# A change to a kernel

A Trainium2 kernel in raw Bass. Each change is traced through the code before it is run; then its result is given, and at the end why.

## The inputs

From the reference program:

~~~python
D_MODEL = 1024
BATCH = 1
SEQ = 512
DEPTH = 2
N_META = 16
BLOCK_Q = 128
N_HEADS_SB = 8
N_HEADS_FOX = 8
HEAD_DIM = D_MODEL // (N_HEADS_SB + N_HEADS_FOX)
D_SB = N_HEADS_SB * HEAD_DIM
D_FOX = N_HEADS_FOX * HEAD_DIM
D_IN_ATTN = 3 * D_SB + 3 * D_FOX + N_HEADS_FOX
D_FF = 2816
POOL_WINDOWS = (2, 4, 8, 16)
N_POOL_GROUPS = len(POOL_WINDOWS)
POOL_GROUP = D_MODEL // N_POOL_GROUPS
RMS_EPS = 1e-6
N_EVEN = (DEPTH + 1) // 2
N_ODD = DEPTH // 2
kernel_name = "hybrid_stickbreak_fox_pool_macaron"
_drawn_inputs = setup_inputs
def setup_inputs(seed: int = 0) -> dict:
    key = jax.random.key(seed)
    ks = jax.random.split(key, 20)
    f32 = jnp.float32
    nrm = lambda k, shp, s: jax.random.normal(k, shp, f32) * s
    return {
        "x": nrm(ks[0], (BATCH, SEQ, D_MODEL), 1.0),
        "meta_tokens": nrm(ks[1], (N_META, D_MODEL), 1.0),
        "g_ffn1": 1.0 + nrm(ks[2], (DEPTH, D_MODEL), 0.02),
        "w_ffn1_in": nrm(ks[3], (DEPTH, D_MODEL, 2 * D_FF), D_MODEL ** -0.5),
        "w_ffn1_out": nrm(ks[4], (DEPTH, D_FF, D_MODEL), D_FF ** -0.5),
        "g_mix": 1.0 + nrm(ks[5], (DEPTH, D_MODEL), 0.02),
        "g_ffn2": 1.0 + nrm(ks[6], (DEPTH, D_MODEL), 0.02),
        "w_ffn2_in": nrm(ks[7], (DEPTH, D_MODEL, 2 * D_FF), D_MODEL ** -0.5),
        "w_ffn2_out": nrm(ks[8], (DEPTH, D_FF, D_MODEL), D_FF ** -0.5),
        "w_attn_in": nrm(ks[9], (N_EVEN, D_MODEL, D_IN_ATTN), D_MODEL ** -0.5),
        "b_forget": 2.0 + nrm(ks[10], (N_EVEN, N_HEADS_FOX), 0.1),
        "w_attn_out": nrm(ks[11], (N_EVEN, D_SB + D_FOX, D_MODEL), (D_SB + D_FOX) ** -0.5),
        "w_pool": nrm(ks[12], (N_ODD, N_POOL_GROUPS, POOL_GROUP, POOL_GROUP), POOL_GROUP ** -0.5),
        "pool_scale": 1.0 + nrm(ks[13], (N_ODD, D_MODEL), 0.02),
        "g_final": 1.0 + nrm(ks[14], (D_MODEL,), 0.02),
    }
def setup_inputs(seed=0):
    import zlib
    import numpy as np
    out = dict(_drawn_inputs(seed))
    spreads = {}
    factors = {'g_ffn1': 4.646,
     'g_mix': 3.177,
     'g_ffn2': 5.957,
     'b_forget': 49.592,
     'pool_scale': 18.685,
     'g_final': 8.22}
    for name, (base, spread) in spreads.items():
        noise = np.random.default_rng([zlib.crc32(name.encode()), seed]).standard_normal(out[name].shape)
        drawn = base * np.exp(spread * noise) if base else spread * noise
        out[name] = __import__('jax').numpy.asarray(drawn.astype(out[name].dtype))
    for name, factor in factors.items():
        out[name] = (out[name] * factor).astype(out[name].dtype)
    return out
~~~

## The kernel

This version passes the check below. Parts that the changes do not touch are left out, as marked.

~~~python
import concourse.bass as bass
from concourse import mybir
from contextlib import ExitStack
import numpy as np
F32 = mybir.dt.float32
F32R = mybir.dt.float32r
ACT = mybir.ActivationFunctionType
ALU = mybir.AluOpType
AXX = mybir.AxisListType.X
P = 128
D = 1024
DK = D // P
META = 16
SEQ = 512
T = META + SEQ
HALF = T // 2
# ... lines 17 to 20 left out
OUT_BANK = [3, 0, 1, 2, 0, 1, 2, 3]
KH = DK // 2
# ... lines 23 to 28 left out
RING = 4
UNIT = 8 * P
AHEAD = 2
QT = 5
# ... lines 33 to 35 left out
G_FFN1, G_MIX, G_FFN2, G_FINAL, G_POOL = (0, 1), (2, 3), (4, 5), 6, 7
# ... lines 37 to 39 left out
        self.gain, self.which, self.layer, self.last, self.swapped = gain, which, layer, last, swapped
        self.late = n0 == 0 or last
        self.blocks = []
# ... lines 43 to 55 left out
    for at, (kind, which, layer, gain) in enumerate(order):
        ph = Phase(kind, n, t, x, s, xg, gain, which, layer, at == len(order) - 1, swapped)
# ... lines 58 to 80 left out
def trunk(nc, x, meta_tokens, g_ffn1, w_ffn1_in, w_ffn1_out, g_mix, g_ffn2, w_ffn2_in, w_ffn2_out,
          w_attn_in, b_forget, w_attn_out, w_pool, pool_scale, g_final, out):
    PHASES, UNITS = plan()
# ... lines 84 to 86 left out
    with ctx:
        def sb(name, shape, dt=F32, at=ctx):
            return at.enter_context(nc.sbuf_tensor(name, shape, dt))
        def sem(name):
            return ctx.enter_context(nc.semaphore(name))
# ... lines 92 to 96 left out
        w_hi = [sb(f"w_hi{i}", [P, UNIT], F32R) for i in range(RING)]
        w_lo = [sb(f"w_lo{i}", [P, UNIT], F32R) for i in range(RING)]
        rinv = sb("rinv", [P, T])
        sumsq = sb("sumsq", [P, T])
        gains = sb("gains", [P, 8 * DK])
        ident = sb("ident", [P, P])
        ones = sb("ones", [P, P])
# ... lines 104 to 107 left out
        eps_col = sb("eps_col", [P, 1])
        root_col = sb("root_col", [P, 8])
        rinv_col = sb("rinv_col", [P, 8])
        sq = sb("sq", [P, T])
# ... lines 112 to 128 left out
        y_out = x_in
        z_tok = sb("z_tok", [P, QT, D], F32, boot)
        y_gained = z_tok[:, :, :].rearrange("p a c -> p (a c)")
# ... lines 132 to 166 left out
        for i, at in enumerate((0, 2 * P, 5 * P, 9 * P)):
            turned_p.append(c_room[:, at:at + (i + 2) * P].rearrange("p (b q) -> p b q", q=P).bitcast(F32))
        probs = [qk_room[:, 5 * P:7 * P], spare[7], sq, qk_room[:, 0:5 * P]]
        v_flat = v_tok[:, :, :, :].rearrange("p a b c -> p (a b c)")
        fg, fg_abs, fg_sum, fg_one = (v_flat[0:NH, at:at + T] for at in (0, T, 2 * T, QT * SEQ))
# ... lines 172 to 174 left out
        psum = [ctx.enter_context(nc.psum_tensor(f"pair{i}", [P, 2, 512], F32)) for i in range(4)]
        landed = [sem(f"landed{i}") for i in range(RING)]
        hi_ready = sem("hi_ready")
        lo_ready = sem("lo_ready")
        unit_done = sem("unit_done")
        drained = sem("drained")
# ... lines 181 to 186 left out
        sq_ready = sem("sq_ready")
        sq_added = sem("sq_added")
        sums_done = sem("sums_done")
# ... lines 190 to 195 stand in the diff
        first_landed = sem("first_landed")
        rows_landed = sem("rows_landed")
        consts = sem("consts")
# ... lines 199 to 204 left out
        y_turned = sem("y_turned")
        y_apart = sem("y_apart")
        y_first = sem("y_first")
        y_second = sem("y_second")
        y_stored = sem("y_stored")
# ... lines 210 to 233 left out
        scaled = sem("scaled")
# ... lines 235 to 240 left out
        FINAL_X = PHASES[-1].x0
# ... lines 242 to 264 left out
        def halves(ph_last):
            if ph_last:
                return [(0, 0, SEQ, META)]
            return [(0, 0, HALF, 0), (1, 0, HALF, HALF)]
        def pair_of(i, last=False):
            return psum[i][:, 0, :] if last else psum[i][:, :, 0:HALF]
        def tok(ap, last=False):
# ... lines 272 to 284 left out
        def s_psum(g):
            return psum[1][:, 0, :] if g % 2 == 0 else psum[2][:, :, :].rearrange("p a b -> p (a b)")
        FIRST_S = 384
# ... lines 288 to 293 stand in the diff
            t0 = (META if ph_last else 0) + half * width(ph_last)
            return slice(t0, t0 + width(ph_last))
        def raw_pair(n):
# ... lines 297 to 306 left out
        def t_part(X, v, i, last):
            at = i * KH * HALF
            return X[v][:, :, :].rearrange("p k t -> p (k t)")[:, at:at + KH * width(last)]
# ... lines 310 to 317 left out
        TERMS = ((w_hi, 0), (w_hi, 1), (w_lo, 0))
        FFNS = [ph for ph in PHASES if ph.kind == "ffn"]
# ... lines 320 to 337 left out
        def v_bank(r):
            bank = r + 3 if r < QT else 6 + (r + 1) % 2
# ... lines 340 to 349 left out
        def stage_heads(sp, ph):
            def stage_qk(hp, e):
                rows = slice(HD * e, HD * (e + 1))
                head = 2 * hp + e
                def put(dst, src):
                    sp.dma_start(dst.bitcast(F32), src).then_inc(staged[e], 16)
# ... lines 356 to 396 left out
        def attn_pe(pe, ph, product, out_first, sums, X, A):
            def group(i, first=False):
                for j in range(4):
                    if first and j == 3:
                        pe.wait_ge(root_ready, ph.s0 + 1)
# ... lines 402 to 432 left out
            def stick_scores(hp, g):
# ... lines 434 to 439 left out
                for q in (sb_qq[e], sb_ql[e]):
                    mm = nc.tensor.matmul(z[:, 0:nq], sb_kk[e][:, k0:k0 + P], q[:, q0:T], start=q is sb_qq[e], stop=True,
                                          skip_group_check=True)
# ... lines 443 to 465 left out
            def sticks(hp, g):
# ... lines 467 to 475 left out
                if s == 0:
                    later, c0 = softplus[g % 2][:, nq:nq + META], P
                else:
                    later, c0 = stick[:, k0 + P:T], k0 + P - q0
                nc.tensor.matmul(z[:, c0:nq], neg_ones[:, :], later, start=False, stop=True,
                                 skip_group_check=True).then_inc(sticks_done, 1)
# ... lines 482 to 513 left out
            def fox_values(hp, g):
# ... lines 515 to 518 left out
                for b in range(s + 2):
                    mm = nc.tensor.matmul(o_main[rows, 1, q0 - META:q0 - META + P], head_v[e][:, 1, b, :],
                                          turned_p[s][:, b, :], start=(b == 0), stop=(b == s + 1),
                                          skip_group_check=True)
# ... lines 523 to 563 left out
        def attn_act(act, ph, split, tail, root, X, A):
# ... lines 565 to 595 left out
            def act_step(hp, g, first):
# ... lines 597 to 619 left out
                if s == 0:
                    nc.scalar.activation(first_probs[0:META, :], s_psum(g)[0:META, FIRST_S:FIRST_S + META], ACT.Exp,
                                         bias=stats[0:META, 2, 0:1], accum_out=stats[0:META, 2, 1:2]).then_inc(first_exp, 1)
# ... lines 623 to 652 left out
        def attn_dve(dve, ph, split, tail, inverse, X, A):
# ... lines 654 to 695 left out
            def dve_step(hp, g, first):
# ... lines 697 to 714 left out
                nc.vector.scalar_tensor_tensor(softplus[g % 2][:, 0:w], z_psum(g)[:, 0:w], 0.0, log1p[g % 2][:, 0:w],
                                               ALU.max, ALU.add).then_inc(sp_done, 1)
                if s > 0:
# ... lines 718 to 721 left out
                    if s == 1:
                        nc.vector.tensor_tensor(stick[:, SEQ:T], stick[:, SEQ:T], softplus[(g - 1) % 2][:, nq:nq + META],
                                                ALU.add).then_inc(stick_tail, 1)
                        dve.wait_ge(stick_tail, 2 * hp + e + 1)
                    nc.vector.tensor_tensor(stick[:, q1:T], stick[:, q1:T], softplus[(g - 1) % 2][:, 0:nq],
                                            ALU.add).then_inc(stick_ready, 1)
# ... lines 728 to 734 left out
                nc.vector.reciprocal(stats[:, g % 2, 2:3], stats[:, g % 2, 1:2]).then_inc(p_inv, 1)
                dve.wait_ge(p_inv, c + 1)
                p = probs[s][:, 0:nk]
                nc.vector.tensor_scalar(p, p, stats[:, g % 2, 2:3], None, ALU.mult).then_inc(p_done, 1)
                if s == 0:
                    dve.wait_ge(first_exp, 2 * hp + e + 1)
                    nc.vector.reciprocal(stats[0:META, 2, 2:3], stats[0:META, 2, 1:2]).then_inc(first_inv, 1)
                    dve.wait_ge(first_inv, 2 * hp + e + 1)
                    nc.vector.tensor_scalar(first_probs[0:META, :], first_probs[0:META, :], stats[0:META, 2, 2:3], None,
                                            ALU.mult).then_inc(first_p, 1)
# ... lines 745 to 747 left out
            def fox_turned(hp, g):
# ... lines 749 to 751 left out
                src = s_psum(g)
                if s == 0:
                    nc.vector.tensor_copy(first_turned[0:META, :], src[0:META, FIRST_T:FIRST_T + META])
                nc.vector.tensor_copy(turned_p[s][:, :, :],
                                      src[:, 0:(s + 2) * P].rearrange("p (b q) -> p b q", q=P)).then_inc(pt_out, 1)
# ... lines 757 to 769 left out
            with dve.Fori(0, 2) as i:
                for j in range(4):
# ... lines 772 to 776 left out
                    hm = tok(h[:, m, :])
                    nc.vector.tensor_tensor(hm, pair_of(j), hm, ALU.add).then_inc(drained, 1)
# ... lines 779 to 794 left out
        def _(sp):
# ... lines 796 to 802 left out
            def dst(j, nk, width=P):
                return raw[j][:, 0:nk * width].rearrange("p (k c) -> p k c", c=width)
            def fetch_to(n, j, nk, src, width=P, free=None):
                if not isinstance(n, int) or n >= RING:
                    sp.wait_ge(lo_ready, n - RING + 1 if free is None else free)
                sp.dma_start(dst(j, nk, width), src).then_inc(landed[j], 16)
            for ph in PHASES:
                if ph.kind == "ffn":
                    wi, wo = w_in[ph.which][ph.layer], w_out[ph.which][ph.layer]
                    for n0, t0, f0, nf, plain, pairs in ph.blocks:
# ... lines 813 to 821 left out
                        n1 = n0 + 2 * nf
                        for m in range(DK):
                            free = pairs[m // 2 - 2].n + 2 if m < RING else None
                            fetch_to(n1 + m, m % RING, nf, strip(wo, f0 * P, nf, m * P), P, free)
                elif ph.kind == "attn":
                    sp.dma_start(wf_raw[:, :, :], w_attn_in[0, :, 6 * SEQ:6 * SEQ + NH].rearrange("(k p) c -> p k c", p=P))\
# ... lines 828 to 835 left out
                            stage_heads(sp, ph)
                else:
                    for j in range(4):
# ... lines 839 to 844 stand in the diff
            sp.wait_ge(y_stored, 32 * (SEQ // P))
        def land_wait(eng, n, j):
            eng.wait_ge(landed[j], (n - j) * (16 // RING) + 16)
        @block.scalar
        def _(act):
# ... lines 850 to 854 left out
            def split(n, j):
                if isinstance(n, int) and n >= UNITS:
# ... lines 857 to 860 left out
                nc.scalar.activation(w_hi[j][:, :], raw[j][:, :], ACT.Copy).then_inc(hi_ready, 1)
            def tail(m, x1, X, gain, lo):
                v = h[:, m, lo:T]
                if gain is not None:
                    nc.scalar.activation(X[0][:, m, lo:T], v, ACT.Copy,
                                         scale=gains[:, gain * DK + m:gain * DK + m + 1] if isinstance(m, int)
                                         else gains[:, bass.ds(m + gain * DK, 1)]).then_inc(xg_hi_ready, 1)
                elif lo:
                    nc.scalar.activation(y_gained[:, m * SEQ:(m + 1) * SEQ], v, ACT.Copy,
                                         scale=gains[:, G_FINAL * DK + m:G_FINAL * DK + m + 1]).then_inc(scaled, 1)
                wait_apart(act, sq_added, x1)
                nc.scalar.activation(sq[:, lo:T], v, ACT.Square).then_inc(sq_ready, 1)
            def root(s, last):
                act.wait_ge(sums_done, s + 1)
                lo = META if last else 0
                nc.scalar.activation(tok(sq[:, :], last), pair_of(3, last), ACT.Sqrt, scale=1.0 / D,
                                     bias=eps_col[:, 0:1]).then_inc(root_ready, 1)
# ... lines 878 to 883 left out
            def t_high(ph, fi, X, i):
# ... lines 885 to 887 left out
                else:
                    act.wait_ge(unit_done, ph.blocks[0][5][0].n)
                copied(t_part(X, 0, i, ph.last), b_part(blocks_x, T_ORDER[i], ph.last)).then_inc(t_hi, 1)
            def a_high(p):
# ... lines 892 to 896 left out
                copied(w_hi[0][:, :], raw[p.n % RING]).then_inc(hi_ready, 1)
            def s23_high(p):
# ... lines 899 to 903 left out
                copied(w_hi[1][:, :], S23).then_inc(s23_hi, 1)
            def s14_high(p, prev):
# ... lines 906 to 911 left out
                copied(w_hi[2][:, :], s14(p.q)).then_inc(s14_hi, 1)
            def a22_high(p, two_before):
# ... lines 914 to 918 left out
                copied(a22(w_hi, p.q), raw_pair(p.n)[:, 3, :]).then_inc(hi_ready, 1)
# ... lines 920 to 1026 left out
            for ph in PHASES:
                X, A = B[ph.swapped], B[not ph.swapped]
                lo = META if ph.last else 0
                if ph.kind == "ffn":
                    fi = FFNS.index(ph)
                    for b, (n0, t0, f0, nf, plain, pairs) in enumerate(ph.blocks):
# ... lines 1033 to 1039 left out
                        n1 = n0 + 2 * nf
                        final = b == len(ph.blocks) - 1
# ... lines 1042 to 1044 left out
                        if not final:
                            nxt = ph.blocks[b + 1][5][0]
                            for m in range(DK - AHEAD):
                                split(n1 + m + AHEAD, (m + AHEAD) % RING)
                            a_high(nxt)
                            s23_high(nxt)
# ... lines 1051 to 1057 stand in the diff
                elif ph.kind == "attn":
                    attn_act(act, ph, split, tail, root, X, A)
                else:
                    split(ph.n0 + 3, 3)
                    act.wait_ge(sums_done, ph.s0 + 1)
                    nc.scalar.activation(root_col[:, 0:4], psum[0][:, 0, 0:4], ACT.Sqrt, scale=1.0 / D, bias=eps_col[:, 0:1])
                    nc.scalar.activation(root_col[0:META, 4:5], psum[0][0:META, 0, 4:5], ACT.Sqrt, scale=1.0 / D,
                                         bias=eps_col[0:META, 0:1]).then_inc(root_ready, 1)
                    act.wait_ge(rinv_ready, ph.s0 + 1)
                    for a in range(QT):
# ... lines 1068 to 1072 left out
                        nc.scalar.activation(z_tok[0:kn, a, 0:512], psum[z_pair(a)][0:kn, 0, :], ACT.Copy,
                                             scale=rinv_col[0:kn, a:a + 1]).then_inc(z_first, 1)
                    for ahead in range(4, 7):
                        split(ph.n0 + ahead, ahead % RING)
                    for m in range(DK):
                        if m % 2 == 0:
                            act.wait_ge(pool_added, m // 2 + 1)
# ... lines 1080 to 1094 stand in the diff
                if isinstance(n, int) and n >= UNITS:
                    return
                dve.wait_ge(hi_ready, n + 1)
                nc.vector.tensor_tensor(w_lo[j][:, :], raw[j][:, :], w_hi[j][:, :], ALU.subtract).then_inc(lo_ready, 1)
            def tail_gained(m, xg1, X, gain, lo):
                if gain is not None:
                    dve.wait_ge(xg_hi_ready, xg1 + 1)
                    g = gains[:, gain * DK + m:gain * DK + m + 1] if isinstance(m, int) else gains[:, bass.ds(m + gain * DK, 1)]
                    nc.vector.scalar_tensor_tensor(X[1][:, m, lo:T], h[:, m, lo:T], g, X[0][:, m, lo:T],
                                                   ALU.mult, ALU.subtract).then_inc(xg_ready, 1)
            def tail_sum(x1, lo):
                dve.wait_ge(sq_ready, x1 + 1)
                dve.wait_ge(sq_added, x1)
                nc.vector.tensor_tensor(sumsq[:, lo:T], sumsq[:, lo:T], sq[:, lo:T], ALU.add).then_inc(sq_added, 1)
            def tail(m, x1, xg1, X, gain, lo):
                tail_gained(m, xg1, X, gain, lo)
                tail_sum(x1, lo)
            def inverse(s, last):
                dve.wait_ge(root_ready, s + 1)
                lo = META if last else 0
                nc.vector.reciprocal(rinv[:, lo:T], sq[:, lo:T]).then_inc(rinv_ready, 1)
                nc.vector.memset(sumsq[:, :], 0.0).then_inc(zeroed, 1)
                dve.wait_ge(rinv_ready, s + 1)
                dve.wait_ge(zeroed, s + 2)
            def x_half(ph, fi, kh):
                count_ge(dve, t_lo, 4 * fi)
                w, lo = width(ph.last), META if ph.last else 0
                for kk in range(KH):
                    k = KH * kh + kk
                    g = gains[:, ph.gain_in * DK + k:ph.gain_in * DK + k + 1]
                    nc.vector.scalar_tensor_tensor(
                        blocks_x[:, 2 * kh:2 * kh + 2, kk * w:(kk + 1) * w],
                        h[:, k, lo:T].rearrange("p (a b) -> p a b", a=2), g,
                        rinv[:, lo:T].rearrange("p (a b) -> p a b", a=2), ALU.mult, ALU.mult).then_inc(x_blocks, 1)
# ... lines 1129 to 1133 left out
            def t_sum(ph, fi, i):
# ... lines 1135 to 1145 left out
                else:
                    nc.vector.tensor_tensor(blk(B21), blk(B21), blk(B22), ALU.add).then_inc(t_sums, 1)
# ... lines 1148 to 1151 left out
            def weight_sums_13(p):
# ... lines 1153 to 1157 left out
                nc.vector.tensor_tensor(s13(p.q), a[:, 0:4:3, :], a[:, 2:3, :].to_broadcast([P, 2, HALF_K]),
                                        ALU.add).then_inc(s13_done, 1)
            def weight_sum_2(p):
                dve.wait_ge(s13_done, p.s + 1)
                nc.vector.tensor_tensor(sums_w[:, 0, :], sums_w[:, 1, :], raw_pair(p.n)[:, 3, :], ALU.add).then_inc(s2_done, 1)
            def weight_sum_4(p):
                dve.wait_ge(s2_done, p.s + 1)
                nc.vector.tensor_tensor(s4(p.q), sums_w[:, 0, :], raw_pair(p.n)[:, 1, :], ALU.add).then_inc(s4_done, 1)
            def a_low(p):
                dve.wait_ge(hi_ready, p.n + 1)
                nc.vector.tensor_tensor(w_lo[0][:, :], raw[p.n % RING], w_hi[0][:, :], ALU.subtract).then_inc(lo_ready, 1)
            def a22_low(p):
                dve.wait_ge(hi_ready, p.n + 2)
                nc.vector.tensor_tensor(a22(w_lo, p.q), raw_pair(p.n)[:, 3, :], a22(w_hi, p.q),
                                        ALU.subtract).then_inc(lo_ready, 1)
            def s23_low(p):
                dve.wait_ge(s23_hi, p.s + 1)
                nc.vector.tensor_tensor(w_lo[1][:, :], S23, w_hi[1][:, :], ALU.subtract).then_inc(s23_lo, 1)
            def s14_low(p):
                dve.wait_ge(s14_hi, p.s + 1)
                nc.vector.tensor_tensor(w_lo[2][:, :], s14(p.q), w_hi[2][:, :], ALU.subtract).then_inc(s14_lo, 1)
# ... lines 1179 to 1185 left out
            def gated(p, lo):
# ... lines 1187 to 1189 left out
                nc.vector.tensor_tensor(hid[:, lo:T], hid[:, lo:T], silu[:, lo:T], ALU.mult).then_inc(hid_ready, 1)
# ... lines 1191 to 1197 left out
            def gate_out(ph, n):
                dve.wait_ge(unit_done, n + 1)
                nc.vector.tensor_tensor(tok(gate[:, :], ph.last), pair_of(n % RING, ph.last), tok(rinv[:, :], ph.last),
                                        ALU.mult).then_inc(drained, 1)
            def up_out(ph, n, t):
                dve.wait_ge(unit_done, n + 1)
                count_ge(dve, act_ready, t)
                nc.vector.tensor_tensor(tok(hid[:, :], ph.last), pair_of(n % RING, ph.last), tok(rinv[:, :], ph.last),
                                        ALU.mult).then_inc(drained, 1)
            def plain_gated(n, t, lo):
                dve.wait_ge(silu_ready, t + 1)
                dve.wait_ge(drained, n + 1)
                nc.vector.tensor_tensor(hid[:, lo:T], hid[:, lo:T], silu[:, lo:T], ALU.mult).then_inc(hid_ready, 1)
# ... lines 1211 to 1284 left out
            def pair_dve(ph, fi, X, A, pairs, p, plain, lo):
# ... lines 1286 to 1304 left out
                nc.vector.tensor_tensor(gate[:, times(ph.last, 0)], psum[1][:, p.q, 0:w], parts[:, P1_PART, 0:w],
                                        ALU.add).then_inc(c11_out, 1)
# ... lines 1307 to 1323 left out
            nc.vector.memset(sumsq[:, :], 0.0).then_inc(zeroed, 1)
            dve.wait_ge(zeroed, 1)
            dve.wait_ge(gains_t, 1)
            nc.vector.tensor_copy(gains[:, 0:2 * DK], psum[2][:, 0, 0:2 * DK]).then_inc(gains_ready, 1)
# ... lines 1328 to 1340 left out
            nc.vector.tensor_copy(gains[:, 2 * DK:8 * DK], psum[2][:, 0, 2 * DK:8 * DK]).then_inc(gains_ready, 1)
# ... lines 1342 to 1350 left out
            for ph in PHASES:
                X, A = B[ph.swapped], B[not ph.swapped]
                lo = META if ph.last else 0
                if ph.kind == "ffn":
                    fi = FFNS.index(ph)
                    for b, (n0, t0, f0, nf, plain, pairs) in enumerate(ph.blocks):
# ... lines 1357 to 1363 left out
                        n1 = n0 + 2 * nf
                        final = b == len(ph.blocks) - 1
                        if final:
                            split(n1 + AHEAD, AHEAD)
                        def add_out(m):
                            dve.wait_ge(unit_done, n1 + m + 1)
                            hm = tok(h[:, m, :], ph.last)
                            nc.vector.scalar_tensor_tensor(hm, pair_of(OUT_BANK[m], ph.last), 0.5, hm,
                                                           ALU.mult, ALU.add).then_inc(drained, 1)
                        if not final:
                            nxt = ph.blocks[b + 1][5][0]
                            for m in range(DK):
# ... lines 1376 to 1382 left out
                                    a_low(nxt)
                                    s23_low(nxt)
                                    s14_low(nxt)
# ... lines 1386 to 1392 stand in the diff
                                if m != 3 and m != 7:
                                    split(n1 + m + AHEAD + 1, (m + AHEAD + 1) % RING)
                                dve.wait_ge(drained, n1 + m + 1)
# ... lines 1396 to 1398 left out
                else:
                    split(ph.n0 + 3, 3)
                    dve.wait_ge(root_ready, ph.s0 + 1)
                    nc.vector.reciprocal(rinv_col[:, 0:4], root_col[:, 0:4])
                    nc.vector.reciprocal(rinv_col[0:META, 4:5], root_col[0:META, 4:5]).then_inc(rinv_ready, 1)
                    nc.vector.memset(sumsq[:, :], 0.0).then_inc(zeroed, 1)
                    dve.wait_ge(rinv_ready, ph.s0 + 1)
                    for a in range(QT):
# ... lines 1407 to 1411 left out
                        nc.vector.tensor_scalar(z_tok[0:kn, a, 512:D], psum[z_pair(a)][0:kn, 1, :],
                                                rinv_col[0:kn, a:a + 1], None, ALU.mult).then_inc(z_second, 1)
# ... lines 1414 to 1416 left out
                    def add_pooled(m):
                        dve.wait_ge(pool_done, m + 1)
                        nc.vector.scalar_tensor_tensor(
                            h[:, m, META:T], psum[m // 2][:, m % 2, :], gains[:, G_POOL * DK + m:G_POOL * DK + m + 1],
                            h[:, m, META:T], ALU.mult, ALU.add).then_inc(drained if m % 2 else pool_added, 1)
                    for m in range(6):
                        add_pooled(m)
                    for m in range(DK):
                        if m % 2:
                            dve.wait_ge(drained, ph.n0 + m // 2 + 1)
                        else:
                            dve.wait_ge(pool_added, m // 2 + 1)
# ... lines 1429 to 1441 stand in the diff
                pe.wait_ge(lo_ready, n + 1)
                if not isinstance(n, int) or n >= RING:
                    pe.wait_ge(drained, n - RING + 1)
                for k in range(nk):
                    if ready is not None:
                        pe.wait_ge(ready, ready0 + k + 1)
                    blk = slice(k * P, (k + 1) * P)
                    for w, v in TERMS:
                        for bank, c0, cols, t0 in halves(last):
                            mm = nc.tensor.matmul(psum[j][:, bank, c0:c0 + cols], w[j][:, blk],
                                                  rhs[v][:, k, t0:t0 + cols],
                                                  start=(k == 0 and w is w_hi and v == 0),
                                                  stop=(k == nk - 1 and w is w_lo))
                mm.then_inc(unit_done, 1)
            def out_first(n, rhs):
                pe.wait_ge(lo_ready, n + 1)
                pe.wait_ge(drained, n - RING + 1)
                for k in (0, 1, 2, 4, 5, 6, 3, 7):
                    if k == 3:
                        pe.wait_ge(o_split, 3 * NH // 2)
                    blk = slice(k * P, (k + 1) * P)
                    for w, v in TERMS:
                        for bank, c0, cols, t0 in halves(False):
                            mm = nc.tensor.matmul(psum[0][:, bank, c0:c0 + cols], w[0][:, blk], rhs[v][:, k, t0:t0 + cols],
                                                  start=(k == 0 and w is w_hi and v == 0),
                                                  stop=(k == 7 and w is w_lo))
# ... lines 1468 to 1482 left out
            def last_plain(n, j, rhs, last):
                pe.wait_ge(lo_ready, n + 1)
# ... lines 1485 to 1496 left out
            def seventh(dst, slot, c0, rhs, last, fresh):
                w_ = width(last)
                for kk in range(KH):
                    for w, v in TERMS:
                        mm = nc.tensor.matmul(dst, w[slot][:, c0 + kk * P:c0 + (kk + 1) * P],
                                              rhs[v][:, kk * w_:(kk + 1) * w_],
                                              start=(fresh and kk == 0 and w is w_hi and v == 0), stop=True,
                                              skip_group_check=True)
# ... lines 1505 to 1514 left out
            def fourth_product(ph, fi, X, p):
                if p.head == 0:
                    pe.wait_ge(t_lo, 4 * fi + T4 + 1)
                pe.wait_ge(lo_ready, p.n + 2)
# ... lines 1519 to 1521 left out
            def pair_pe(ph, fi, X, pairs, p):
                prev = pairs[p.head - 1] if p.head else None
                two = pairs[p.head - 2] if p.head >= 2 else None
                w = width(ph.last)
                y, x, z = (psum[i][:, p.q, 0:w] for i in range(3))
                pe.wait_ge(lo_ready, p.n + 1)
                if two is not None:
                    pe.wait_ge(silu_ready, two.t + 1)
# ... lines 1530 to 1533 left out
                if two is not None:
                    pe.wait_ge(c11_out, two.s + 1)
# ... lines 1536 to 1547 left out
                if two is not None:
                    pe.wait_ge(drained, two.n + 2)
                elif prev is None:
                    pe.wait_ge(t_lo, 4 * fi + T3 + 1)
                    pe.wait_ge(drained, last_in(p.n, 2) + 1)
                seventh(z, 1, HALF_K, t_operand(X, T3, ph.last), ph.last, True).then_inc(p7_done, 1)
                if prev is None:
                    pe.wait_ge(t_lo, 4 * fi + T1 + 1)
# ... lines 1556 to 1565 stand in the diff
            def pool_pe(ph, X):
                n0 = ph.n0
                def by_token(a, g):
                    t, kn = key_tile(a)
                    for k in range(2):
                        for v, w in ((0, w_hi), (0, w_lo), (1, w_hi)):
                            mm = nc.tensor.matmul(
                                psum[z_pair(a)][0:kn, g // 2, g % 2 * 2 * P:(g % 2 + 1) * 2 * P],
                                X[v][:, 2 * g + k, t:t + kn], w[g][:, k * 2 * P:(k + 1) * 2 * P],
                                start=(k == 0 and v == 0 and w is w_hi), stop=(k == 1 and v == 1))
                    return mm
                for g in range(4):
                    pe.wait_ge(lo_ready, n0 + g + 1)
# ... lines 1579 to 1585 left out
                pe.wait_ge(sq_added, ph.x0)
                for a in range(QT):
                    t, kn = key_tile(a)
                    mm = nc.tensor.matmul(psum[0][0:kn, 0, a:a + 1], sumsq[:, t:t + kn], ones[:, 0:1],
                                          start=True, stop=True)
                mm.then_inc(sums_done, 1)
                for a in range(2, QT):
                    if a == 2:
                        pe.wait_ge(drained, n0)
                    elif a == 3:
                        pe.wait_ge(root_ready, ph.s0 + 1)
# ... lines 1597 to 1606 left out
                for m in range(DK):
                    b = band[:, m * P * len(WINDOWS) // D, :]
                    for a in range(QT):
# ... lines 1610 to 1617 left out
                        c0 = max(t - META, 0)
# ... lines 1619 to 1623 left out
            def sums(s, x1, n, last):
                pe.wait_ge(sq_added, x1)
# ... lines 1626 to 1630 left out
                mm.then_inc(sums_done, 1)
# ... lines 1632 to 1655 left out
            def first_three(ph, X):
                for j in range(3):
                    pe.wait_ge(lo_ready, ph.n0 + j + 1)
                    if ph.n0 > 0:
                        pe.wait_ge(drained, ph.n0 + j - RING + 1)
                for k in range(DK):
# ... lines 1662 to 1667 left out
                    for j in range(3):
                        for w, v in ((w_hi, 0), (w_hi, 1), (w_lo, 0)):
                            for bank, c0, cols, t0 in halves(ph.last):
                                mm = nc.tensor.matmul(psum[j][:, bank, c0:c0 + cols], w[j][:, blk],
                                                      X[v][:, k, t0:t0 + cols],
                                                      start=(k == 0 and w is w_hi and v == 0),
                                                      stop=(k == DK - 1 and w is w_lo))
# ... lines 1675 to 1678 left out
            for ph in PHASES:
                X, A = B[ph.swapped], B[not ph.swapped]
                if ph.kind == "ffn":
                    fi = FFNS.index(ph)
                    for b, (n0, t0, f0, nf, plain, pairs) in enumerate(ph.blocks):
                        if plain:
                            first_three(ph, X)
                            pe.wait_ge(root_ready, ph.s0 + 1)
# ... lines 1687 to 1693 left out
                        n1 = n0 + 2 * nf
                        pe.wait_ge(lo_ready, n1 + 1)
                        pe.wait_ge(drained, last_in(n0, 3) + 1 if not plain and n0 > 0 else n0 + 2 * plain)
                        out_steps(n1, 0, 0, 2, nf, A, ph.last, t0)
                        third_product(ph, last_p)
                        fourth_product(ph, fi, X, last_p)
                        out_steps(n1, 0, 2, nf - 1, nf, A, ph.last, t0)
                        pe.wait_ge(lo_ready, n1 + 2)
# ... lines 1702 to 1708 stand in the diff
                            elif m == 3:
                                pe.wait_ge(drained, n1)
                            elif 3 < m < 7:
                                pe.wait_ge(drained, n1 + m - 2)
# ... lines 1713 to 1735 stand in the diff
                nc.gpsimd.memset(t[:, :], {id(ident): 0.0, id(neg_tri): -1.0, id(causal): 0.0}[id(t)]).then_inc(consts, 1)
            nc.gpsimd.memset(ones[:, :], 1.0).then_inc(consts, 1)
            nc.gpsimd.memset(neg_ones[:, :], -1.0).then_inc(consts, 1)
            nc.gpsimd.memset(eps_col[:, :], EPS).then_inc(consts, 1)
# ... lines 1740 to 1748 left out
            for ph in PHASES:
                if ph.kind != "attn":
                    continue
# ... lines 1752 to 1754 left out
                for e in range(2):
# ... lines 1756 to 1759 left out
                    nc.gpsimd.memset(sb_kk[e][:, T:SEQ + P].bitcast(F32), 0.0).then_inc(aug_ones, 1)
# ... lines 1761 to 1833 left out
~~~

## The check

Each version is built for the chip and then run in the instruction-level simulator with its race detector on. The run must end, and the outputs must be finite and agree with the reference within bounds. A version can fail by a data race, a semaphore race, a deadlock, NaN or inf, wrong values, a read of memory that it has not written, or a refusal by the build. The simulator fills memory that was never written with NaN and refuses most reads of bytes that still belong to an earlier tile.

## Change 1, to the kernel above

~~~diff
--- before.py
+++ after.py
@@ -190,6 +190,9 @@
         root_ready = sem("root_ready")
         rinv_ready = sem("rinv_ready")
         x_landed = [sem(f"x_landed{i}") for i in range(4)]
+        half_done = sem("half_done")
+        half_added = sem("half_added")
+        sq_last = sem("sq_last")
         meta_landed = sem("meta_landed")
         meta_turned = sem("meta_turned")
         meta_drained = sem("meta_drained")
@@ -288,6 +291,12 @@
         FIRST_T = 2 * P
         o_main = psum[3]
         o_first = psum[1][:, 1, 0:2 * META].rearrange("p (a b) -> p a b", a=2)
+        def half_of(half):
+            return slice(META + half * 2 * P, META + (half + 1) * 2 * P)
+        def half_number(m, half):
+            return 3 * half + m - 5 + 1
+        def y_second_bank(a):
+            return (psum[0][:, 0, :], psum[1][:, 1, :], psum[2][:, 0, :], psum[1][:, 0, :])[a]
         def width(ph_last):
             return SEQ // 2 if ph_last else HALF
         def times(ph_last, half):
@@ -839,6 +848,8 @@
                         fetch_to(ph.n0 + j, j, 2, w_pool[0, j].rearrange("(k p) c -> p k c", p=P), 2 * P)
             for t in range(SEQ // P):
                 for half, done in ((0, y_first), (1, y_second)):
+                    if t == 3 and half == 0:
+                        continue
                     cols = slice(half * 512, (half + 1) * 512)
                     sp.wait_ge(done, t + 1)
                     sp.dma_start(out[0, t * P:(t + 1) * P, cols], y_out[:, t, cols]).then_inc(y_stored, 16)
@@ -1051,7 +1062,7 @@
                             s14_high(nxt, None)
                             a22_high(nxt, None)
                         else:
-                            for m in range(DK):
+                            for m in range(5 if ph.last else DK):
                                 split(n1 + m + AHEAD + 1, (m + AHEAD + 1) % RING)
                                 act.wait_ge(drained, n1 + m + 1)
                                 tail(m, ph.x0 + m, X, ph.gain, lo)
@@ -1080,15 +1091,43 @@
                         else:
                             act.wait_ge(drained, ph.n0 + m // 2 + 1)
                         tail(m, ph.x0 + m, A, ph.gain, META)
+            def scaled_half(m, half):
+                at = m * SEQ + half * 2 * P
+                nc.scalar.activation(y_gained[:, at:at + 2 * P], h[:, m, half_of(half)], ACT.Copy,
+                                     scale=gains[:, G_FINAL * DK + m:G_FINAL * DK + m + 1]).then_inc(scaled, 1)
+            def tail_half(m, half):
+                act.wait_ge(half_added, half_number(m, half))
+                act.wait_ge(sq_added, FINAL_X + 5 + (m - 5) + 2 * half)
+                if m < DK - 1:
+                    scaled_half(m, half)
+                nc.scalar.activation(sq[:, half_of(half)], h[:, m, half_of(half)], ACT.Square)\
+                  .then_inc(sq_ready if m < DK - 1 else sq_last, 1)
+                if m == DK - 1:
+                    scaled_half(m, half)
+            def last_root(half):
+                act.wait_ge(sums_done, len(PHASES) + 1 + half)
+                nc.scalar.activation(root_col[:, 2 * half:2 * half + 2], psum[3][:, 1, 2 * half:2 * half + 2], ACT.Sqrt,
+                                     scale=1.0 / D, bias=eps_col[:, 0:1]).then_inc(root_ready, 1)
+            def first_columns(half):
+                act.wait_ge(rinv_ready, len(PHASES) + 1 + half)
+                for t in (2 * half, 2 * half + 1):
+                    src = y_out[:, t, 0:512] if t % 2 else psum[t][:, 1, :]
+                    nc.scalar.activation(y_out[:, t, 0:512], src, ACT.Copy, scale=rinv_col[:, t:t + 1]).then_inc(y_first, 1)
             act.wait_ge(y_turned, 4)
-            nc.scalar.activation(y_out[:, 3, 0:512], psum[3][:, 1, :], ACT.Copy).then_inc(y_apart, 1)
-            act.wait_ge(sums_done, len(PHASES) + 1)
-            nc.scalar.activation(root_col[:, 0:4], psum[3][:, 1, 0:4], ACT.Sqrt, scale=1.0 / D,
-                                 bias=eps_col[:, 0:1]).then_inc(root_ready, 1)
-            act.wait_ge(rinv_ready, len(PHASES) + 1)
-            for t in range(SEQ // P):
-                src = psum[t][:, 1, :] if t < 3 else y_out[:, 3, 0:512]
-                nc.scalar.activation(y_out[:, t, 0:512], src, ACT.Copy, scale=rinv_col[:, t:t + 1]).then_inc(y_first, 1)
+            for t in (1, 3):
+                nc.scalar.activation(y_out[:, t, 0:512], psum[t][:, 1, :], ACT.Copy).then_inc(y_apart, 1)
+            for m in (5, 6, 7):
+                tail_half(m, 0)
+            tail_half(5, 1)
+            last_root(0)
+            act.wait_ge(y_apart, 2)
+            first_columns(0)
+            tail_half(6, 1)
+            tail_half(7, 1)
+            last_root(1)
+            first_columns(1)
+            act.wait_ge(y_first, 4)
+            act.dma_start(out[0, 3 * P:4 * P, 0:512], y_out[:, 3, 0:512]).then_inc(y_stored, 16)
         @block.vector
         def _(dve):
             def split(n, j):
@@ -1386,7 +1425,7 @@
                                 add_out(m)
                             a22_low(nxt)
                         else:
-                            for m in range(DK):
+                            for m in range(5 if ph.last else DK):
                                 if m == 3 or m == 7:
                                     split(n1 + m + AHEAD + 1, (m + AHEAD + 1) % RING)
                                 add_out(m)
@@ -1429,13 +1468,37 @@
                         tail(m, ph.x0 + m, xg_base(ph) + m, A, ph.gain, META)
                         if m + 6 < DK:
                             add_pooled(m + 6)
-            dve.wait_ge(root_ready, len(PHASES) + 1)
-            nc.vector.reciprocal(rinv_col[:, 0:4], root_col[:, 0:4]).then_inc(rinv_ready, 1)
-            dve.wait_ge(rinv_ready, len(PHASES) + 1)
-            for t in range(SEQ // P):
-                dve.wait_ge(y_turned, 4 + t + 1)
-                nc.vector.tensor_scalar(y_out[:, t, 512:D], psum[t][:, 0, :], rinv_col[:, t:t + 1], None,
-                                        ALU.mult).then_inc(y_second, 1)
+            def add_half(m, half):
+                dve.wait_ge(half_done, half_number(m, half))
+                hm = h[:, m, half_of(half)]
+                nc.vector.scalar_tensor_tensor(hm, psum[OUT_BANK[m]][:, 0, half * 2 * P:(half + 1) * 2 * P], 0.5, hm,
+                                               ALU.mult, ALU.add).then_inc(half_added, 1)
+            def sum_half(m, half):
+                x1 = FINAL_X + 5 + (m - 5) + 2 * half
+                dve.wait_ge(sq_ready, x1 + 1)
+                dve.wait_ge(sq_added, x1)
+                nc.vector.tensor_tensor(sumsq[:, half_of(half)], sumsq[:, half_of(half)], sq[:, half_of(half)],
+                                        ALU.add).then_inc(sq_added, 1)
+            def second_columns(half):
+                dve.wait_ge(root_ready, len(PHASES) + 1 + half)
+                two = slice(2 * half, 2 * half + 2)
+                nc.vector.reciprocal(rinv_col[:, two], root_col[:, two]).then_inc(rinv_ready, 1)
+                dve.wait_ge(rinv_ready, len(PHASES) + 1 + half)
+                for t in (2 * half, 2 * half + 1):
+                    dve.wait_ge(y_turned, 4 + t + 1)
+                    nc.vector.tensor_scalar(y_out[:, t, 512:D], y_second_bank(t), rinv_col[:, t:t + 1], None,
+                                            ALU.mult).then_inc(y_second, 1)
+            for m in (5, 6):
+                add_half(m, 0)
+                sum_half(m, 0)
+            add_half(7, 0)
+            add_half(5, 1)
+            sum_half(5, 1)
+            second_columns(0)
+            add_half(6, 1)
+            sum_half(6, 1)
+            add_half(7, 1)
+            second_columns(1)
         @block.tensor
         def _(pe):
             def product(n, j, nk, rhs, last, ready=None, ready0=0):
@@ -1556,10 +1619,26 @@
                 pe.wait_ge(s14_lo, p.s + 1)
                 pe.wait_ge(u2_out, p.s + 1)
                 seventh(y, 2, 0, t_operand(X, T1, ph.last), ph.last, False).then_inc(p5_done, 1)
+            def out_half(m, half, nf, rhs):
+                for k in range(nf):
+                    for w, v in TERMS:
+                        c0 = half * 2 * P
+                        mm = nc.tensor.matmul(psum[OUT_BANK[m]][:, 0, c0:c0 + 2 * P], w[m % RING][:, k * P:(k + 1) * P],
+                                              rhs[v][:, k, half_of(half)], start=(k == 0 and w is w_hi and v == 0),
+                                              stop=(k == nf - 1 and w is w_lo), skip_group_check=True)
+                mm.then_inc(half_done, 1)
+            def last_sums(half):
+                pe.wait_ge(sq_last, half + 1)
+                pe.wait_ge(sq_added, FINAL_X + 7 + 2 * half)
+                for t in (2 * half, 2 * half + 1):
+                    for src in (sumsq, sq):
+                        mm = nc.tensor.matmul(psum[3][:, 1, t:t + 1], src[:, META + t * P:META + (t + 1) * P], ones[:, 0:1],
+                                              start=src is sumsq, stop=src is sq, skip_group_check=True)
+                mm.then_inc(sums_done, 1)
             def turn_y(m, tiles, bank):
-                pe.wait_ge(scaled, m + 1)
                 for a in tiles:
-                    mm = nc.tensor.transpose(psum[a][:, bank, (m % 4) * P:(m % 4 + 1) * P],
+                    dst = psum[a][:, 1, :] if bank else y_second_bank(a)
+                    mm = nc.tensor.transpose(dst[:, (m % 4) * P:(m % 4 + 1) * P],
                                              y_gained[:, m * SEQ + a * P:m * SEQ + (a + 1) * P], ident[:, :])
                     if m % 4 == 3:
                         mm.then_inc(y_turned, 1)
@@ -1702,7 +1781,7 @@
                         pe.wait_ge(silu_ready, last_p.t + 1)
                         out_steps(n1, 1, 0, 2, nf, A, ph.last, t0)
                         out_steps(n1, 0, nf - 1, nf, nf, A, ph.last, t0)
-                        for m in range(1, DK):
+                        for m in range(1, 5 if ph.last and b == len(ph.blocks) - 1 else DK):
                             pe.wait_ge(lo_ready, n1 + m + 1)
                             if m == 2:
                                 pe.wait_ge(c11_out, last_p.s + 1)
@@ -1713,23 +1792,34 @@
                             elif m == 7:
                                 pe.wait_ge(drained, n1 + 1)
                             out_steps(n1, m, 2 if m == 1 else 0, nf, nf, A, ph.last, t0)
-                            if ph.last and b == len(ph.blocks) - 1 and m <= 4:
+                            if ph.last and b == len(ph.blocks) - 1:
+                                pe.wait_ge(scaled, m)
                                 turn_y(m - 1, range(4), 1)
                 elif ph.kind == "attn":
                     attn_pe(pe, ph, product, out_first, sums, X, A)
                 else:
                     pool_pe(ph, X)
-            for a in range(SEQ // P):
-                pe.wait_ge(drained, UNITS - 4 + a + 1)
-                for m in range(4, 7):
-                    turn_y(m, [a], 0)
-            turn_y(7, range(4), 0)
-            pe.wait_ge(y_apart, 1)
-            pe.wait_ge(sq_added, FINAL_X + DK)
-            for t in range(SEQ // P):
-                mm = nc.tensor.matmul(psum[3][:, 1, t:t + 1], sumsq[:, META + t * P:META + (t + 1) * P], ones[:, 0:1],
-                                      start=True, stop=True)
-            mm.then_inc(sums_done, 1)
+            n1, nf = UNITS - DK, PHASES[-1].blocks[-1][3]
+            for m in (5, 6, 7):
+                pe.wait_ge(lo_ready, n1 + m + 1)
+                pe.wait_ge(drained, n1 + m - 2 if m < 7 else n1 + 1)
+                out_half(m, 0, nf, A)
+            out_half(5, 1, nf, A)
+            pe.wait_ge(drained, n1 + 5)
+            pe.wait_ge(y_apart, 2)
+            pe.wait_ge(scaled, 8)
+            for m in (4, 5, 6, 7):
+                turn_y(m, (0, 1), 0)
+            last_sums(0)
+            out_half(6, 1, nf, A)
+            out_half(7, 1, nf, A)
+            pe.wait_ge(half_added, half_number(6, 1))
+            pe.wait_ge(scaled, 10)
+            for m in (4, 5, 6):
+                turn_y(m, (2, 3), 0)
+            last_sums(1)
+            pe.wait_ge(scaled, 11)
+            turn_y(7, (2, 3), 0)
         @block.gpsimd
         def _(pool):
             for t in (ident, neg_tri, causal):
~~~

### Trace

1. Hunks in order.
   - Semaphores `half_done`, `half_added` and `sq_last` are added.
   - Helpers `half_of`, `half_number` and `y_second_bank` are added.
   - SP skips the store of t=3, half 0.
   - ACT's last loop stops at m=4. It gains `tail_half`, `last_root` and `first_columns`, two `y_apart` copies, and a DMA of its own.
   - DVE's last loop stops at m=4. It gains `add_half`, `sum_half` and `second_columns`.
   - PE gains `out_half` and `last_sums`. `turn_y` loses its inner wait and takes new banks. The unit loop stops at m=4, and the tail is rewritten over psum pairs 0 to 3.

2. Half numbering. `3 * half + m - 5 + 1` gives (5,0)=1, (6,0)=2, (7,0)=3, (5,1)=4, (6,1)=5, (7,1)=6. PE issues `out_half` in exactly that order, and DVE issues `add_half` in the same order. Each count therefore names one event.

3. Square sums. Tails 0 to 4 leave `sq_added` at FINAL_X+5. `sum_half` uses x1 = +5, +6, +7, +8 for (5,0), (6,0), (5,1), (6,1). ACT raises `sq_ready` for those four only, so `sq_ready >= x1 + 1` matches.
   - Can ACT overwrite `sq` early? (6,0) waits for +6, (7,0) for +7, (6,1) for +8 and (7,1) for +9. Each follows the add of the preceding square in that half. (5,1) waits for +7, beyond tail 4's add at +5.
   - Unit 7's square goes to `sq_last` and stays in `sq`. `last_sums` adds `sumsq` (units 0 to 6) and `sq` (unit 7) with `start=src is sumsq, stop=src is sq`. All eight units are counted.

4. `scaled`. The five full tails give 5, then (5,0)=6, (6,0)=7, (7,0)=8, (5,1)=9, (6,1)=10, (7,1)=11. PE waits for 8 before tiles 0 and 1, for 10 before m=4..6 of tiles 2 and 3, and for 11 before m=7. Inside the loop, `pe.wait_ge(scaled, m)` before `turn_y(m - 1, ...)` equals the removed wait. No read of `y_gained` precedes its write.

5. Weights. ACT's m=0..4 splits n1+3 to n1+7, and m=5 would have returned at `n >= UNITS`. DVE does likewise, with m=4 splitting n1+7. `w[m % RING]` takes slots 1, 2, 3 for units 5, 6, 7. PE waits `lo_ready` n1+6, n1+7 and n1+8. Nothing is lost by the shorter loops.

6. Banks for half 0. Unit 5 goes to `psum[1][:, 0]` after `drained >= n1+3` (unit 2). Unit 6 goes to `psum[2][:, 0]` after n1+4 (unit 3). Unit 7 goes to `psum[3][:, 0]` after n1+1 (unit 0). All three previous owners are gone.

7. Second half of unit 5. PE issues `out_half(5, 1, nf, A)` directly after `out_half(7, 0, ...)`. It writes `psum[1][:, 0, 256:512]`. DVE's `add_half(5, 0)` reads `psum[1][:, 0, 0:256]` after `half_done >= 1`. Does anything make PE wait for that read?
   - The waits from half_done=1 to this write are `lo_ready` n1+7 and n1+8 and `drained` n1+4 and n1+1. All of them are raised by DVE work placed before `add_half(5, 0)`.
   - The first PE wait that implies `half_added` is `scaled >= 8`, and it stands after `out_half(5, 1)`.
   - The bytes differ, but bank and all four quadrants are the same. The Trainium skill's PSUM page says that a TensorE write and a VectorE read on one bank × quadrant collide even at disjoint columns, and that guarding must be by bank. This pair has no order.

8. How near is it in time? Two half units (6,0) and (7,0) lie between, each of 3·nf matmuls of 256 columns. DVE has one short add to do once tail 4 is complete. An actual overlap is unlikely, but distance on PE's queue is not an order. A detector that goes by overlap of bytes, or by the simulated instant, could let it through.

9. `start=True` of (5,1) clears the written bits of the whole bank. Half 0's group is finished and its data stays, so its values are not harmed.

10. Other second halves. `out_half(6, 1)` and `out_half(7, 1)` follow `scaled >= 8`. ACT raises that after `half_added >= 3`, so the reads of (6,0) and (7,0) are complete. These two are closed, which leaves (5,1) as the odd one.

11. Transposes.
   - Tile 0 goes to `psum[0][:, 0]` after `drained >= n1+5` (unit 4).
   - Tile 1 goes to `psum[1][:, 1]` after `y_apart >= 2`, which copied the old contents out.
   - Tiles 2 and 3 go to `psum[2][:, 0]` and `psum[1][:, 0]` after `half_added >= 5`, which covers (6,1) and (5,1).
   - `y_turned` becomes 5, 6, 7, 8, matching `4 + t + 1`.

12. `last_sums(0)` writes `psum[3][:, 1, 0:2]` after `y_apart >= 2`. `last_sums(1)` writes the same bank. ACT's read in `last_root(0)` precedes `scaled` 10, because `first_columns(0)` first waits for `rinv_ready`, which needs DVE to have seen `root_ready`. This one is ordered.

13. Deadlock. DVE's `second_columns(0)` needs `last_root(0)`, which needs `last_sums(0)`. That needs `sq_last` 1, `sq_added` +7, `scaled` 8 and `y_apart` 2. All are raised before DVE or ACT blocks there. The (6,1) and (7,1) matmuls then proceed without DVE. No cycle appears.

14. Stores. SP issues seven and ACT one, total 8·16 = 128 = `32 * (SEQ // P)`. ACT waits `y_first >= 4` before its DMA. `first_columns` handles t=0,1,2,3 in order, so SP's `t + 1` holds. `y_apart >= 2` precedes the in-place scaling of y_out tiles 1 and 3.

15. `y_out[:, 1, 0:512]` is now written earlier than before. It aliases `x_in`, and the line placing `x_in` is left out, so no claim is made on it.

16. Weighing. Counts, values and termination agree. The remaining fault is step 7: PE's write of (5,1) and DVE's read of (5,0) in bank 0 of `psum[1]`, with no semaphore between. The expected failure is an unordered PSUM bank conflict. The doubt is whether the detector judges by bank or by bytes.

Verdict before the run: it fails with a data race (chance of passing: 46 in 100).

### Result

The version failed with a data race.

~~~text
PsumBankConflict: PSUM bank conflict (core 0): PE WRITE(pair1) and the earlier DVE READ(pair1) both use PSUM bank 2, partitions 0-31, and nothing orders them: the earlier instruction is DVE instruction #1746 and engine PE is only synchronized with DVE instructions through #1744.
Prior Instruction I-8479 : DVE TensorScalarPtr wait:S[half_done]>=1 out=[dt.float32@h_set+2656:[[4224, 128], [1, 256]]] in=[dt.float32@pair1_set:[[1024, 128], [1, 256]], 0.5, dt.float32@h_set+2656:[[4224, 128], [1, 256]]] op0=AluOpType.mult reverse0=False op1=AluOpType.add reverse1=False apply_transpose=False is_tensor_scalar_addr=False is_scalar_tensor_tensor=True is_tensor_tensor_scan=False negate_second_output=False  update:S[half_added]++1
Current Instruction I-22494 :  PE Matmult out=[dt.float32@pair1_set+256:[[1024, 128], [1, 256]]] in=[dt.float32r@b1_hi_set+272:[[4224, 128], [1, 256]], dt.float32r@w_hi1_set:[[1024, 128], [1, 128]]] start_tensor_calc=True stop_tensor_calc=False tile_size=(128, 128) tile_position=(0, 0) 
~~~

## Trying a fix

Step 7 found this: the message's PE WRITE at pair1+256 is `out_half(5, 1, nf, A)`, and DVE #1746 is `add_half(5, 0)`, in bank 2. PE knows DVE only through #1744. A wait for `half_added` 1 supplies the missing order; step 10 covers the other halves.

~~~diff
--- before.py
+++ after.py
@@ -1805,4 +1805,5 @@
                 pe.wait_ge(drained, n1 + m - 2 if m < 7 else n1 + 1)
                 out_half(m, 0, nf, A)
+            pe.wait_ge(half_added, half_number(5, 0))
             out_half(5, 1, nf, A)
             pe.wait_ge(drained, n1 + 5)
~~~

`half_added` reaches 1 only after the DVE read. That add needs `half_done` 1, already issued by PE, and tail 4, which needs nothing later from PE, so no cycle forms. No count changes. Units 6 and 7 stay ordered through `scaled` 8, and the transposes of tiles 2 and 3 through `half_added` 5. The main doubt is a hidden fault in the new tail, such as the earlier write of `y_out` tile 1, whose storage rests on a left-out line. Chance of passing: 85 in 100.

The patched version passed the check.

The run confirms that the detector finds no other fault; nothing was run on a chip. The patch cures the missing order with one wait. It gives up the overlap of `out_half(5, 1, nf, A)` with `add_half(5, 0)` and with the DVE work queued before that add; the split into halves stays. The forecast's doubt about `y_out` tile 1 rested on a left-out line; the check raised nothing there.

## Why change 1 failed

The deciding rule, in the Trainium skill's PSUM page, is that accesses by different engines to PSUM must be ordered per bank and quadrant, even for disjoint columns. Before the change, unit 5 was written whole, and the next writer of its bank, `turn_y` on tile 1, waited for `drained` at `UNITS - 4 + 2`, which covered unit 5's add.

A chip has no guard here: by that page an overlap raises `PSUM_COLLISION` and the colliding read mostly gets wrong data. Whether the two meet in time, with units 6 and 7 between them, was not run.

The trace in hindsight. The trace's verdict was right, and step 7 decided it. The result settles step 8's doubt: the detector judges by bank and partitions, and does not need overlapping bytes or simulated overlap in time. Steps 10 and 12 hold: `scaled` at 8 implies `half_added` at 3, and `scaled` at 10 implies that `last_root(0)` has done its read, and the patched version passed with no further wait at those places. Step 8's "An actual overlap is unlikely" remains a guess about timing. Step 15 rested on left-out lines and made no claim; the patched version keeps that early write. No second fault was named.

To carry over. When a PSUM output within one bank is split into column halves drained separately by another engine, check that a semaphore orders the matmul of the second half and the drain of the first, whichever of the two comes first, because the conflict is per bank and quadrant and a count on the half's own bytes is not enough.
